# A change to a kernel

A Trainium2 kernel in raw Bass. Each change is traced through the code before it is run; then its result is given, and at the end why.

## The inputs

From the reference program:

~~~python
D_MODEL = 1024
BATCH = 1
SEQ = 128
DEPTH = 2
DEC_BATCH = 1
DEC_SEQ = 256
PAST_LEN = 128
GRID_W = 64
N_HEADS = 8
N_KV_HEADS = 4
HEAD_DIM = 64
KV_GROUP = N_HEADS // N_KV_HEADS
ROPE_THETA = 10000.0
Q_BLOCK = 128
ATTN_Q_W = N_HEADS * HEAD_DIM
ATTN_KV_W = N_KV_HEADS * HEAD_DIM
GMLP_GROUPS = 4
GMLP_CHUNK = 128
GMLP_GROUP_W = 128
GMLP_W = GMLP_GROUPS * GMLP_GROUP_W
DN_HEADS = 4
DN_DK = 128
DN_DV = 128
DN_W = DN_HEADS * DN_DV
DN_CHUNK = 64
CONV_K = 5
N_DIR = 2
N_BRANCH = 3
BRANCH_W = 512
IN_SIZES = (ATTN_Q_W, ATTN_KV_W, ATTN_KV_W, GMLP_W, GMLP_W, 3 * DN_W, N_DIR * DN_HEADS, N_DIR * DN_HEADS, DN_W, N_BRANCH * D_MODEL)
IN_W = sum(IN_SIZES)
FFN_DIM = 2816
N_EXPERTS = 8
TOP_K = 2
EXPERT_DIM = 1408
N_MOD = 6
EPS = 1e-6
kernel_name = 'hybrid_diffusion_prefix_trunk_step'
~~~

The reference program's inputs, by name, type and shape:

~~~text
x_prompt: float32 [1, 128, 1024]
x_sample: float32 [1, 256, 1024]
cache_attn_k: float32 [1, 2, 128, 4, 64]
cache_attn_v: float32 [1, 2, 128, 4, 64]
state_delta: float32 [1, 2, 2, 4, 128, 128]
c: float32 [1, 1024]
c_ctx: float32 [1024]
ada_w: float32 [2, 1024, 6144]
ada_b: float32 [2, 6144]
norms: float32 [2, 4, 1024]
w_in: float32 [2, 1024, 7184]
qk_norm: float32 [2, 2, 64]
gmlp_norm: float32 [2, 512]
gmlp_ws: float32 [2, 4, 128, 128]
gmlp_bs: float32 [2, 4, 128]
dn_conv: float32 [2, 5, 1536]
dn_a_log: float32 [2, 2, 4]
dn_dt_bias: float32 [2, 2, 4]
dn_norm: float32 [2, 128]
w_branch: float32 [2, 3, 512, 1024]
w_out: float32 [2, 1024, 1024]
ffn_w_gate: float32 [1, 1024, 2816]
ffn_w_up: float32 [1, 1024, 2816]
ffn_w_down: float32 [1, 2816, 1024]
moe_router: float32 [1, 1024, 8]
moe_w_gate: float32 [1, 8, 1024, 1408]
moe_w_up: float32 [1, 8, 1024, 1408]
moe_w_down: float32 [1, 8, 1408, 1024]
~~~

## The kernel

This version passes the check below. Parts that the changes do not touch are left out, as marked.

~~~python
import math
from contextlib import ExitStack
import numpy as np
import concourse.bass as bass
from concourse import mybir
F32 = mybir.dt.float32
F32R = mybir.dt.float32r
BF16 = mybir.dt.bfloat16
U32 = mybir.dt.uint32
I32 = mybir.dt.int32
ALU = mybir.AluOpType
ACT = mybir.ActivationFunctionType
AX = mybir.AxisListType
P = 128
D = 1024
KT = D // P
# ... lines 17 to 23 left out
CHUNK = 64
CONV_K = 5
FFN = 2816
NE, ED = 8, 1408
EPS = 1e-6
TOP_K, SLOTS = 2, P
SIDE, REST = 64, 6
VISITS = ((0, None), (1, 0), (None, 1), (2, 2), (None, 3), (3, None))
N_SIDE = 1 + max(s for _, s in VISITS if s is not None)
N_FIX = NE - sum(item is None for item, _ in VISITS)
FIRST = 1 + max(item for item, _ in VISITS if item is not None)
MAX_ITEMS = N_FIX + REST
NI = MAX_ITEMS + 1 + N_SIDE * SIDE // SLOTS
# ... lines 37 to 47 left out
FG, FE = FFN // P, ED // P
C_QA, C_KA, C_U, C_V, C_DN, C_BA, C_Z, C_GATE = 0, 512, 1024, 1536, 2048, 3584, 3600, 4112
NSLOT = 4
SLOT = 4096
# ... lines 52 to 55 left out
T_QKV, T_BA, T_A, T_BT, T_UV, T_G, T_Z = 0, 12, 13, 19, 20, 26, 50
# ... lines 57 to 121 left out
def build(nc, cst_d, x_prompt, x_sample, cache_k, cache_v, state_in, c, c_ctx, ada_w, ada_b, norms, w_in, qk_norm,
# ... lines 123 to 125 left out
    with ctx:
# ... lines 127 to 138 left out
        H = sb_at("hT", KT * TOK)
# ... lines 140 to 146 left out
        rows = sb("rowsT", 64 + 96 + 24 + 120)
        modv = sb("modv", DEPTH * 96)
        sm = sb("small", SMALL)
        def v3(ap, a):
            return ap.rearrange("p (a b) -> p a b", a=a)
# ... lines 152 to 162 left out
        ident, inclL, inclU, same, ones = (cst[:, i * P:(i + 1) * P] for i in range(5))
# ... lines 164 to 205 left out
        CH = slice(0, CHUNK), slice(CHUNK, P)
        def lane_bank(b, x, half=0):
# ... lines 208 to 257 left out
        xslots, yslots = (nc.dram_tensor(n, (NI * SLOTS, D), F32, kind="Internal").ap() for n in ("xslots", "yslots"))
        xg_hi, xg_lo = (v3(gt_split(f"xg_{p}", KT * SLOTS), KT) for p in ("hi", "lo"))
        ehid_hi, ehid_lo = (v3(gt_split(f"ehid_{p}", FE * SLOTS), FE) for p in ("hi", "lo"))
        ehid, esg = gt(512), gt(512)
        ytok, xs = gt(D), gt(D)
        side_y = gt(512)
# ... lines 264 to 266 left out
        before, item = v3(route[:, 2 * P:2 * P + NE * NE], NE), route[:, 2 * P + NE * NE:2 * P + NE * NE + NI]
# ... lines 268 to 284 left out
        side_x, side_ht = v3(H[:, 0:SIDE * KT], KT), v3(H[:, 512:512 + SIDE * FE], FE)
        side_h, side_sg, side_xs = H[:, 1216:1472], H[:, 1472:1728], H[0:SIDE, 1728:1728 + D]
# ... lines 287 to 318 left out
        banks = ctx.enter_context(nc.psum_tensor("bank", [P, 8 * 512], F32))
        B = [banks[:, 512 * i:512 * (i + 1)] for i in range(8)]
# ... lines 321 to 323 left out
        S = {n: sem(n) for n in PER}
        (cst_in, mask_in, rows_in, x_in, bf_ok, rt_mm, rt_ev, side_out, sc_ok, ada_mm, ada_ev, ada_t, ada_cp, mod_ok, lw_in, cache_in, parked,
         unparked, kv_out, st_out, st_in, y_out, gu_g, gu_u, gu_s, gu_f, gu_hi, gu_h, w_hi, w_lo, down_mm, rl_mm, rl_e, ht_mm, ht_ev, route_in,
         ots_full, mw_hi, mv_lo, th_mm, hh_ok, hl_ok, ga_lo, mg_mm, msg_ok, mh_ok, ga_mm, ga_ev, dn_mm, yt_ok,
         route_ok, s_zero, zero_out, rows0, rows1, rows2, xs_in, ys_out, y_a, y_s, xo_ev, sp_turn, act_step, dve_step, pool_step) = (sem(n) for n in (
            "cst_in mask_in rows_in x_in bf_ok rt_mm rt_ev side_out sc_ok ada_mm ada_ev ada_t ada_cp mod_ok lw_in cache_in parked "
            "unparked kv_out st_out st_in y_out gu_g gu_u gu_s gu_f gu_hi gu_h w_hi w_lo down_mm rl_mm rl_e ht_mm ht_ev route_in "
            "ots_full mw_hi mv_lo th_mm hh_ok hl_ok ga_lo mg_mm msg_ok mh_ok ga_mm ga_ev dn_mm yt_ok "
            "route_ok s_zero zero_out rows0 rows1 rows2 xs_in ys_out y_a y_s xo_ev sp_turn act_step dve_step pool_step").split())
        H_BANK = (0, 1, 3, 4, 5, 7)
        moved = (rows0, rows1, rows2)
# ... lines 335 to 342 stand in the diff
            n_item, n_side = VISITS[v + 1] if v + 1 < len(VISITS) else (FIRST, None)
            rows_v = ["rows"] if n_side is not None else []
            hidden_v = [(side_v, b) for b in range(3)] if side_v is not None else []
            turns += hidden_v[0:2] + [("rows", n_side)] * len(rows_v) + hidden_v[2:] if item_v is None else hidden_v + [("rows", n_side)] * len(rows_v)
        def side_bank(s, b):
            alone = [item for item, x in VISITS if x == s][0] is None
            return B[((0, 1, 0) if alone else (4, 5, 4))[b]]
        def side_cols(b, y):
            return 256 if b < M_BLK - 1 or y == 0 else b_width(b) - 256
        def side_pieces(b):
            n = side_cols(b, 1)
            return [(slice(0, P), slice(0, n))] + ([(CH[0], slice(n, 256))] if n < 256 else [])
        def turned(*key):
            return FG + turns.index(key) + 1
        def side_done(s, j):
# ... lines 358 to 363 stand in the diff
            return sum(s is not None for _, s in VISITS[:v])
        def rows_in_by(v):
            n_item, n_side = following(v)
            items = [x for x, _ in VISITS[1:v + 1] + ((n_item, n_side),) if x is not None]
            sides = [x for _, x in VISITS[1:v + 1] + ((n_item, n_side),) if x is not None]
            return 16 * len(items) + 16 * len(sides)
        def visit_of(i):
            return VISITS.index([x for x in VISITS if x[0] == i][0]) if isinstance(i, int) and i < FIRST else i + NE - N_FIX
# ... lines 372 to 393 left out
        M_GU, M_DN, M_SLOT = 6, 4, 5
# ... lines 395 to 455 left out
        def ff_rows(u):
            return range(4 * u, min(4 * u + 4, FG))
# ... lines 458 to 461 left out
        def ff_parts(j):
            u = at_ring("ff", j)
            r0, h0 = slot(u) * SLOT, slot(u + 1) * SLOT
            n, parts = (KT * 256, 2) if j < FF_GU else (len(ff_rows(j - FF_GU)) * D, 1)
            return [(ring[:, r0 + g * n:r0 + (g + 1) * n], ringS[:, h0 + g * n:h0 + (g + 1) * n],
                     ringS[:, r0 + g * n:r0 + (g + 1) * n]) for g in range(parts)]
# ... lines 468 to 470 left out
        for v, (item_v, s) in enumerate(VISITS):
            ahead_v = [(following(v)[1], j) for j in range(2)] if wide_next(v) else []
            if item_v is None:
                slots += [(s, j) for j in range(M_GU + M_DN - 1)] + ahead_v[0:1] + [(s, M_GU + M_DN - 1)] + ahead_v[1:2]
            else:
                slots += ([(s, j) for j in range(2, M_GU + M_DN)] if s is not None else []) + ahead_v
        def m_place(j, split=False):
            if j % M_SLOT == M_SLOT - 1:
# ... lines 479 to 494 stand in the diff
        def m_tiles(j, h):
            k0 = sum(M_PART[j][:h])
            return range(k0, k0 + M_PART[j][h])
# ... lines 498 to 506 left out
        def m_used(eng, j, h, i):
            if j < M_GU:
                eng.wait_ge(mg_mm, G_IT * i + parts_to(j) + h + 1)
            else:
                eng.wait_ge(dn_mm, D_IT * i + parts_to(j, M_GU) + h + 1)
        def m_last(j):
            return len(M_PART[j]) - 1
        def m_upper(act, j, h, i):
            if h == 0:
                act.wait_ge(m_sem(j), m_full(j, visit_of(i)))
            nc.scalar.activation(m_half(w_upper[j % 2], j, h), m_half(m_place(j), j, h), ACT.Copy).then_inc(mw_hi, 1)
        def m_lower(eng, op, j, h, i, done):
            eng.wait_ge(mw_hi, M_IT * i + parts_to(j) + h + 1)
            op.tensor_tensor(m_half(m_place(j, True), j, h), m_half(m_place(j), j, h), m_half(w_upper[j % 2], j, h).bitcast(F32),
                             ALU.subtract).then_inc(done, 1)
        def m_split(pe, j, h, i):
            pe.wait_ge(mv_lo, M_IT * i + parts_to(j) + h + 1)
        def m_dmas(j):
            return 2 if j < M_GU else 1
        def m_sem(j):
            return ots_full if j % M_SLOT == M_SLOT - 1 else s_slot[slot(U_MOE + j % M_SLOT)]
# ... lines 528 to 534 left out
        def _(sp):
            def load(unit, dst, src):
                sp.dma_start(dst, src).then_inc(s_slot[slot(unit)], 16)
# ... lines 538 to 540 left out
            for u, (kind, *at) in enumerate(order):
# ... lines 542 to 562 left out
                elif kind == "w":
# ... lines 564 to 566 left out
                    elif i < 18:
                        n0 = 256 * (i - 14)
                        src = w_branch[layer, :, :, n0:n0 + 256].rearrange("b (k p) n -> p (b k) n", p=P)
                        load(u, wslot(u, 12, 256), src)
                    else:
                        n0 = 512 * (i - 18)
                        load(u, wslot(u, KT, 512), w_out[layer, :, n0:n0 + 512].rearrange("(k p) n -> p k n", p=P))
                elif kind in ("ff_hi", "w_hi"):
                    continue
                elif at[0] < FF_GU:
                    d = ring[:, slot(u) * SLOT:(slot(u) + 1) * SLOT].rearrange("p (g k n) -> p g k n", g=2, k=KT)
                    n0 = 256 * at[0]
                    load(u, d[:, 0], ffn_g[0, :, n0:n0 + 256].rearrange("(k p) n -> p k n", p=P))
                    load(u, d[:, 1], ffn_u[0, :, n0:n0 + 256].rearrange("(k p) n -> p k n", p=P))
# ... lines 581 to 583 left out
            def moe_load(e, j):
                ex = slice(0, 1) if e is None else bass.ds(e, 1)
                g, k, n = m_shape(j)
                r = slice(P * m_first(j), P * (m_first(j) + k))
                d = m_view(m_place(j), j)
                if j < M_GU:
                    n0 = 512 * (j // 2)
                    for g, w in enumerate((moe_g, moe_u)):
# ... lines 592 to 600 stand in the diff
            def store_out(i):
                for half in range(2):
                    sp.wait_ge(yt_ok, 2 * i + half + 1)
                    sp.dma_start(slot_rows(yslots, i)[:, 512 * half:512 * (half + 1)], ytok[:, 512 * half:512 * (half + 1)]).then_inc(ys_out, 16)
            def side_load(s):
                r0 = SIDE0 + SIDE * s
                sp.dma_start(side_xs, xslots[r0:r0 + SIDE, :]).then_inc(xs_in, 16)
            def rows_load(v):
                n_item, n_side = following(v)
# ... lines 610 to 612 left out
                if n_side is not None:
                    if n_side:
                        sp.wait_ge(side_t, turned("rows", n_side - 1))
                    side_load(n_side)
            def used_in(v, j):
                item, s = VISITS[v]
                if item is None:
                    sp.wait_ge(side_mm, side_done(s, j))
# ... lines 621 to 665 left out
            for t in range(NT):
                sp.wait_ge(xo_ev, t + 1)
                dst = y_prompt[0] if t == 0 else y_sample[0, (t - 1) * P:t * P, :]
                sp.dma_start(dst, yrow[0][:, t]).then_inc(y_out, 16)
            sp.wait_ge(y_out, 16 * NT)
        @block.gpsimd
        def _(pool):
# ... lines 673 to 684 left out
            for layer in range(DEPTH):
                wait(pool, "xk", layer, 0)
                for dst, src in ((v3(baw, KT), w_in[layer, :, C_BA:C_BA + 16].rearrange("(k p) n -> p k n", p=P)),
# ... lines 688 to 692 left out
                    pool.dma_start(dst, src).then_inc(lw_in, 16)
# ... lines 694 to 765 left out
            for t in range(NT):
                for j in range(TOP_K):
                    pool.indirect_dma_start(xslots, row_at(t, j), h2tok[:, t], None).then_inc(moved[t], 16)
            n_items = pool.value_load(table[0:1, NI:NI + 1], min_val=N_FIX, max_val=MAX_ITEMS)
# ... lines 770 to 780 stand in the diff
            for t in range(NT):
                for j in range(TOP_K):
                    pool.indirect_dma_start(yrow[j][:, t], None, yslots, row_at(t, j)).then_inc(moved[t], 16)
            pool.wait_ge(unparked, 16 * DEPTH)
# ... lines 785 to 787 left out
        def _(pe):
            mm = nc.tensor.matmul
            def tr(out, in_):
                return nc.tensor.transpose(out, in_, ident)
# ... lines 792 to 884 left out
            for layer in range(DEPTH):
# ... lines 886 to 910 left out
                def row_sums():
# ... lines 912 to 915 left out
                    last.then_inc(S["dst"], 1)
# ... lines 917 to 922 left out
                for j in range(8):
                    if j >= 3:
                        wait(pe, "qkn", layer, j - 1)
                    mm(B[(2, 3, 7)[j % 3]][:, 0:COUT], ident[0:8, j:j + 1].to_broadcast([8, P]), dsq[0:8, 0],
                       start=True, stop=True).then_inc(S["dst"], 1)
# ... lines 928 to 956 left out
                for half in range(2):
                    wait(pe, "kvt_ev", layer, 4 + half)
                    for a in range(2):
                        for n in range(2):
                            src = (kcache if n else qkv[:, 0, 512:768]) if half == 0 else qkv[:, 1 + n, 512:768]
# ... lines 962 to 1155 left out
                for m in range(8):
# ... lines 1157 to 1163 left out
                    raw, low = raw_unit(layer, i), raw_unit(layer, i, True)
# ... lines 1165 to 1236 left out
                if layer == 0:
# ... lines 1238 to 1247 left out
                    for u in range(FF_DN):
# ... lines 1249 to 1253 left out
                        for t in range(NT):
                            if u == 0 and t == NT - 1:
                                pe.wait_ge(gu_h, FG)
# ... lines 1257 to 1267 left out
                else:
# ... lines 1269 to 1306 left out
                    def product(outs, j, h, x_hi, x_lo, n_k):
                        hi, lo = m_view(w_upper[j % 2], j), m_view(m_place(j, True), j)
                        for q in m_tiles(j, h):
                            k = m_first(j) + q
                            for g, out in enumerate(outs):
                                mm(out, x_hi[:, k], hi[:, q, g], start=k == 0, stop=False)
                                mm(out, x_hi[:, k], lo[:, q, g], start=False, stop=False)
                            for g, out in enumerate(outs):
                                last = mm(out, x_lo[:, k], hi[:, q, g], start=False, stop=k == n_k - 1)
                        return last
                    def side_slot(v, j):
                        item, s = VISITS[v]
                        pe.wait_ge(m_sem(j), m_full(j, v))
                        if j == 0:
# ... lines 1321 to 1344 stand in the diff
                        for m in range(2):
                            part = CH[0] if P * m >= side_cols(b, 1) else slice(0, P)
                            n = part.stop
                            last = nc.tensor.transpose(side_bank(s, b)[:, P * m:P * m + n], side_h[part, P * m:P * (m + 1)], ident[part, 0:n])
                        last.then_inc(side_t, 1)
                    def next_rows(v):
                        n_item, n_side = following(v)
                        pe.wait_ge(xs_in, rows_in_by(v))
# ... lines 1353 to 1361 stand in the diff
                        for j in range(M_GU + M_DN):
                            side_slot(v, j)
                            if j in (2, 4):
# ... lines 1365 to 1370 stand in the diff
                    def turn_hidden(b, i):
                        pe.wait_ge(mh_ok, M_BLK * i + b + 1)
                        if b == 2:
                            pe.wait_ge(hl_ok, M_BLK * i + 1)
                        for m in range(b_width(b) // P):
                            last = tr(B[TURN_BANK[b]][:, m * P:(m + 1) * P], ehid[:, m * P:(m + 1) * P])
                        last.then_inc(th_mm, 1)
                    def main_visit(i, v=None, s=None):
                        for j in range(M_GU):
                            b = j // 2
# ... lines 1381 to 1390 stand in the diff
                            if j in (2, 4):
                                turn_hidden(b - 1, i)
                            if s is not None:
                                if j % 2 == 0:
                                    side_turn(s, b)
                                side_slot(v, j + 2)
                        if v is not None:
                            next_rows(v)
                        else:
                            pe.wait_ge(xs_in, rows_in_by(len(VISITS) - 1) + 16 * (i - FIRST + 1))
# ... lines 1401 to 1411 stand in the diff
                                side_slot(v + 1, j - M_GU - 2)
                    for v, (item_v, side_v) in enumerate(VISITS):
                        if item_v is None:
# ... lines 1415 to 1419 left out
                    with pe.Fori(FIRST, n_items) as i:
                        main_visit(i)
                if at["n4"]:
# ... lines 1423 to 1429 stand in the diff
            go = nc.scalar.activation
            link = linker(act, act_step)
            def copy(out, in_):
                return go(out, in_, ACT.Copy)
            act.wait_ge(rt_ev, 5)
            go(scP[:, :, 0:2], rows[:, 160:176].rearrange("p (s k) -> p k s", s=2), ACT.Silu).then_inc(sc_ok, 1)
# ... lines 1436 to 1444 left out
            def row_copies(layer, idx, qs, bank):
                for q in qs:
                    wait(act, "gr_mm", layer, 4 * idx + q + 1)
                    copy(gain_rows[idx][:, q // 2, 512 * (q % 2):512 * (q % 2 + 1)], B[bank[q]][:, :]).then_inc(S["gr_ev"], 1)
            def h_upper(layer, idx, split=True):
                act.wait_ge(mod_ok, 4 * layer + 2 * idx + 1)
                for k in range(0, KT, 2):
# ... lines 1452 to 1456 left out
                    if split:
                        for i, made in enumerate(("h_a", "h_d")):
                            wait(act, made, layer, 4 * idx + k // 2 + 1)
                            copy(hT_hi[:, k + i], hT[:, k + i]).then_inc(S["h_hi"], 1)
            def upper_w(layer, i, m):
# ... lines 1462 to 1472 left out
                copy(upper_block(layer, i, m), wblock(layer, i, m)).then_inc(S["w_up"], 1)
            def ff_upper(j, it=None, only=slice(0, 2)):
# ... lines 1475 to 1477 left out
                for raw, hi, _ in ff_parts(j)[only]:
                    copy(hi, raw).then_inc(w_hi, 1)
            def ada_copy(n, b, buf):
                act.wait_ge(ada_mm, n + 1)
                copy(ada_rows(n, buf), B[ada_bank(n, b)][:, :]).then_inc(ada_ev, 1)
            for layer in range(DEPTH):
                at = ADA_AT[layer]
                def evac(n, out, func=ACT.Copy, width=512):
                    wait(act, "proj_mm", layer, n + 1)
                    src = B[token_bank(n)] if T_A <= n < T_G or n >= T_Z else feature_bank(n)
                    go(out, src[:, 0:width], func).then_inc(S["proj_ev"], 1)
# ... lines 1489 to 1503 left out
                copy(ba_hi, v3(baw, KT)).then_inc(S["w_up"], 1)
                wait(act, "pads", layer, 1)
                for j in range(12):
                    wait(act, "proj_mm", layer, j + 1)
                    copy(pre[:, j, 2:2 + CTX], feature_bank(j)[:, 0:CTX])
                    copy(pre[:, j, CTX + 6:CTX + 6 + LAT], feature_bank(j)[:, CTX:TOK]).then_inc(S["proj_ev"], 1)
# ... lines 1510 to 1513 left out
                copy(baT, feature_bank(T_BA)[0:16, 0:TOK]).then_inc(S["proj_ev"], 1)
# ... lines 1515 to 1517 left out
                for t in range(NT):
                    wait(act, "proj_mm", layer, T_A + t + 1)
                    for a in range(2):
                        src = B[token_bank(T_A + t)][:, 256 * a:256 * a + 256].rearrange("p (b c d) -> p b c d", b=2, c=2)
                        dst = qkv[:, t, 256 * a:256 * a + 256].rearrange("p (c b d) -> p b c d", b=2, c=2)
# ... lines 1523 to 1533 left out
                wait(act, "dst", layer, 1)
# ... lines 1535 to 1538 left out
                copy(ba, v3(B[0][:, 0:48], NT)).then_inc(S["proj_ev"], 1)
# ... lines 1540 to 1570 left out
                for i in range(6):
                    wait(act, "kvt_mm", layer, i + 1)
                    dst = vtok[:, i] if i < 3 else ktok[:, i - 3]
                    copy(dst, v3(B[2 + i][:, :], 4)).then_inc(S["kvt_ev"], 1)
                for i in range(6):
# ... lines 1576 to 1578 left out
                    elif i < 5:
                        copy(kTt[:, :, 256 * (i - 3):256 * (i - 2)], v3(B[2 + i][:, :], 2)).then_inc(S["tr_ev"], 1)
                    else:
                        copy(wsT, B[7][:, :]).then_inc(S["tr_ev"], 1)
                for t in range(NT):
                    wait(act, "b_t", layer, t + 1)
                    copy(oT[:, 1, :, t * P:(t + 1) * P], v3(B[5 + t][:, :], 4)).then_inc(S["b_ev"], 1)
                n_at = 4 * NT
                for i in range(n_at + 4):
# ... lines 1588 to 1600 left out
                    if 1 <= i <= n_at:
# ... lines 1602 to 1606 left out
                        copy(PTb[:, j % 2, :, 0:w], two(6, w)).then_inc(S["at_pt"], 1)
                    if i >= 7 and i % 4 == 3:
                        t = i // 4 - 1
                        wait(act, "at_ot", layer, t + 1)
                        copy(oT[:, 0, :, t * P:(t + 1) * P], v3(B[t % 2][:, :], 4)).then_inc(S["at_o"], 1)
# ... lines 1612 to 1619 left out
                for pair in range(3):
# ... lines 1621 to 1630 left out
                    for x in range(2):
                        copy(D_MT[x], lane_bank(4, x)).then_inc(S["d_we"], 1)
                    gates_of(pair, "turn")
                    for s in range(1, LAST + 1):
                        wait(act, "d_w", layer, 5 * pair + s)
                        for x in range(2):
                            copy(D_W[x], lane_bank(2, x)).then_inc(S["d_we"], 1)
# ... lines 1638 to 1640 left out
                    for half in range(2):
                        copy(D_KWs[:, :, :, CH[half]], kw_bank(half)).then_inc(S["d_uwe"], 1)
# ... lines 1643 to 1652 left out
                for t in range(NT):
                    wait(act, "oc_mm", layer, 3)
                    copy(oT[:, 2, :, t * P:(t + 1) * P], v3(B[2 + t][:, :], 4)).then_inc(S["oc_ev"], 1)
# ... lines 1656 to 1659 left out
                def split_unit(i):
# ... lines 1661 to 1663 left out
                    copy(wb_hi[(i - 15) % 2], raw_unit(layer, i)).then_inc(S["o_up"], 1)
                def split_out(name):
# ... lines 1666 to 1668 left out
                    copy(wo_upper(name), raw_unit(layer, i)[:, k0:k1]).then_inc(S["o_up"], 1)
                def split_merged(m):
                    wait(act, "br_ev", layer, m + 1)
                    copy(merged_hi[:, m], merged[:, m]).then_inc(S["o_up"], 1)
                sigmoids(0)
                wait(act, "oc_ev", layer, 3)
                for b in range(3):
                    copy(o_hi[:, 4 * b:4 * b + 4], oT[:, b]).then_inc(S["o_up"], 1)
# ... lines 1677 to 1738 left out
                else:
                    h_upper(layer, 1, False)
                    act.wait_ge(ht_mm, 2 * NT)
                    for n in range(2 * NT):
                        copy(h2tok[:, n // 2, 512 * (n % 2):512 * (n % 2 + 1)], B[H_BANK[n]][:, :]).then_inc(ht_ev, 1)
# ... lines 1744 to 1746 left out
                    def gathered(i):
                        for half in range(2):
                            act.wait_ge(ga_mm, 2 * i + half + 1)
                            copy(xg_hi[:, 4 * half:4 * half + 4], v3(B[4 + half][:, :], 4)).then_inc(ga_ev, 1)
                    def hidden_upper(b, i):
                        act.wait_ge(th_mm, M_BLK * i + b + 1)
                        n = b_width(b) // P
                        copy(ehid_hi[:, 4 * b:4 * b + n], v3(B[TURN_BANK[b]][:, 0:n * P], n)).then_inc(hh_ok, 1)
                    def gate_silu(b, i):
                        act.wait_ge(mg_mm, G_IT * i + parts_to(2 * b + 2))
                        n = b_width(b)
                        go(esg[:, 0:n], B[GU_BANK[b][0]][:, 0:n], ACT.Silu).then_inc(msg_ok, 1)
                    def ahead(j, h, i):
                        j2, i2 = (j + 2, i) if j + 2 < M_GU + M_DN else (j + 2 - M_GU - M_DN, i + 1)
# ... lines 1761 to 1771 stand in the diff
                            last = go(side_sg[ps, cs], side_bank(s, b)[ps, cs], ACT.Silu)
                        last.then_inc(side_s, 1)
                    def side_copy(s, b):
                        act.wait_ge(side_t, turned(s, b))
                        out, turned_b = side_ht[:, 4 * b:], v3(side_bank(s, b)[:, 0:2 * P], 2)
                        for y in range(2):
# ... lines 1778 to 1788 stand in the diff
                        side_silu(s, 0)
                        side_copy(s, 0)
                        side_silu(s, 1)
                        side_copy(s, 1)
# ... lines 1793 to 1805 stand in the diff
                        for b in range(M_BLK):
                            ahead(2 * b, 0, i)
                            ahead(2 * b, 1, i)
                            if b:
# ... lines 1810 to 1812 left out
                            if b < M_BLK - 1:
                                ahead(2 * b + 1, 0, i)
                                gate_silu(b, i)
                                ahead(2 * b + 1, 1, i)
                                if s is not None:
                                    side_silu(s, b + 1)
                        gate_silu(M_BLK - 1, i)
# ... lines 1820 to 1846 stand in the diff
                    gathered(0)
                    for v, (item_v, side_v) in enumerate(VISITS):
                        if item_v is None:
                            side_visit(v)
                        else:
                            item_upper(item_v, following(v)[0] is None, v, side_v)
                    act.wait_ge(route_ok, 5)
                    last_item = act.value_load(table[0:1, NI + 1:NI + 2], min_val=N_FIX - 1, max_val=MAX_ITEMS - 1)
                    with act.Fori(FIRST, last_item) as i:
                        item_upper(i, False)
# ... lines 1857 to 1863 stand in the diff
                act.wait_ge(moved[t], 64)
                go(yrow[0][:, t], yrow[0][:, t], ACT.Copy, scale=m8[:, 8 * t:8 * t + 1]).then_inc(y_a, 1)
            def sum_root(t):
                act.wait_ge(y_s, t + 1)
# ... lines 1868 to 1876 left out
        def _(dve):
# ... lines 1878 to 1888 left out
            for i, (lo, n) in enumerate(((0, 64), (64, 96), (160, 24), (184, 120))):
                dve.wait_ge(rt_mm, 4)
                v.tensor_copy(rows[:, lo:lo + n], B[0][:, i * P:i * P + n]).then_inc(rt_ev, 1)
# ... lines 1892 to 1894 left out
            def ada_take(n, b):
                layer, i = divmod(n, ADA_U)
                dve.wait_ge(ada_t, n + 1)
                dst = mod[:, layer].rearrange("p a k s -> p (a k) s")[:, 4 * i:4 * i + 4]
                v.tensor_tensor(dst, v3(B[ada_bank(n, b)][:, 0:8], 4), bc(adab[:, layer, 4 * i:4 * i + 4], 2), ALU.add).then_inc(ada_cp, 1)
# ... lines 1900 to 1911 left out
            def x_diag(layer, idx, t):
                wait(dve, "x_rt", layer, NT * idx + t + 1)
                link(v.reciprocal(xss[:, t:t + 1], xss[:, t:t + 1]))
                v.tensor_scalar(diag[:, t], ident, xss[:, t:t + 1], None, ALU.mult).then_inc(S["x_dg"], 1)
# ... lines 1916 to 1932 left out
            for layer in range(DEPTH):
# ... lines 1934 to 1969 left out
                for j in range(8):
                    wait(dve, "dst", layer, j + 2)
# ... lines 1972 to 2135 left out
                def low_part(name, out, raw, high):
                    wait(dve, "o_up", layer, O_UP.index(name) + 1)
                    v.tensor_tensor(out, raw, high.bitcast(F32), ALU.subtract).then_inc(S["o_lo"], 1)
# ... lines 2139 to 2184 left out
                def lower_parts(j, it=None, only=slice(0, 2)):
                    for g, (raw, hi, lo) in list(enumerate(ff_parts(j)))[only]:
                        dve.wait_ge(w_hi, ff_part(j, it, g))
                        v.tensor_tensor(lo, raw, hi.bitcast(F32), ALU.subtract).then_inc(w_lo, 1)
# ... lines 2189 to 2233 left out
                else:
# ... lines 2235 to 2321 left out
                    def side_gate(s, b):
                        dve.wait_ge(side_s, FG + M_BLK * s + b + 1)
# ... lines 2324 to 2327 left out
                    def side_visit(v_):
                        s = VISITS[v_][1]
                        i, n_side = following(v_)
# ... lines 2331 to 2335 left out
                    def hidden_lower(b, i):
                        dve.wait_ge(hh_ok, M_BLK * i + b + 1)
                        n = b_width(b) // P
                        ks = slice(4 * b, 4 * b + n)
                        v.tensor_tensor(ehid_lo[:, ks], v3(B[TURN_BANK[b]][:, 0:n * P], n), ehid_hi[:, ks].bitcast(F32),
                                        ALU.subtract).then_inc(hl_ok, 1)
                    def hidden_gate(b, i):
                        n = b_width(b)
                        dve.wait_ge(msg_ok, M_BLK * i + b + 1)
                        v.tensor_tensor(ehid[:, 0:n], B[GU_BANK[b][1]][:, 0:n], esg[:, 0:n], ALU.mult).then_inc(mh_ok, 1)
                    def half_lower(j, h, i, s=None):
                        if s is not None and h == 0:
                            dve.wait_ge(side_mm, side_done(s, j))
# ... lines 2349 to 2429 left out
~~~

## The check

Each version is built for the chip and then run in the instruction-level simulator with its race detector on. The run must end, and the outputs must be finite and agree with the reference within bounds. A version can fail by a data race, a semaphore race, a deadlock, NaN or inf, wrong values, a read of memory that it has not written, or a refusal by the build. The simulator fills memory that was never written with NaN and refuses most reads of bytes that still belong to an earlier tile.

## Change 1, to the kernel above

~~~diff
--- before.py
+++ after.py
@@ -335,8 +335,8 @@
         Y_BANK, T_BANK, ROW_BANK = (4, 6, 0), (2, 3, 4, 5), (6, 7, 4, 5)
         def y_of(t):
             return banks[:, 512 * Y_BANK[t]:512 * Y_BANK[t] + D]
-        GU_BANK, TURN_BANK, OUT_BANK = ((0, 1), (6, 7), (0, 1)), (2, 3, 2), (3, 2)
-        SIDE_ROWS, SIDE_DOWN = 6, (7, 6)
+        GU_BANK, TURN_BANK, OUT_BANK = ((0, 1), (6, 7), (0, 1)), (2, 3, 2), (3, 6)
+        SIDE_DOWN = 7
         side_mm, side_s, side_g, side_t, side_u, side_yt = gu_g, gu_s, gu_f, gu_u, gu_h, gu_hi
         turns = []
         for v, (item_v, side_v) in enumerate(VISITS):
@@ -358,6 +358,10 @@
             return FG + slots.index((s, j)) + 1
         def following(v):
             return VISITS[v + 1] if v + 1 < len(VISITS) else (FIRST, None)
+        def rows_bank(v):
+            return B[6 if VISITS[v][0] is None else 0]
+        def items_before(v):
+            return sum(item is not None for item, _ in VISITS[:v])
         def wide_next(v):
             return None not in following(v)
         def sides_before(v):
@@ -479,16 +483,16 @@
                 return (otS if split else OT)[:, 0:SLOT]
             k = slot(U_MOE + j % M_SLOT)
             return (ringS if split else ring)[:, k * SLOT:(k + 1) * SLOT]
-        M_PART = ((1, 1, 2), (2, 2), (2, 2), (2, 2), (2, 2), (2, 2), (3, 3), (3, 2), (3, 3), (3, 2))
+        M_PART = ((1, 1, 2), (2, 2), (2, 2), (2, 2), (2, 2), (2, 2), (2, 1), (2, 1), (2, 1), (1, 1))
         def parts_of(j):
             return range(len(M_PART[j]))
         def parts_to(j, first=0):
             return sum(len(M_PART[x]) for x in range(first, j))
         G_IT, D_IT, M_IT = parts_to(M_GU), parts_to(M_GU + M_DN, M_GU), parts_to(M_GU + M_DN)
         def m_shape(j):
-            return (2, 4, 512 if j < M_GU - 2 else 384) if j < M_GU else (1, 6 - j % 2, 512)
+            return (2, 4, 512 if j < M_GU - 2 else 384) if j < M_GU else (2, min(3, FE - 3 * (j - M_GU)), 512)
         def m_first(j):
-            return 4 * (j % 2) if j < M_GU else 6 * (j % 2)
+            return 4 * (j % 2) if j < M_GU else 3 * (j - M_GU)
         M_BLK = M_GU // 2
         def b_width(b):
             return m_shape(2 * b)[2]
@@ -592,9 +596,8 @@
                         src = w[0, ex, r, n0:n0 + n].rearrange("a (k p) n -> p (a k) n", p=P)
                         sp.dma_start(d[:, :, g], src).then_inc(m_sem(j), 16)
                 else:
-                    n0 = 512 * ((j - M_GU) // 2)
-                    src = moe_d[0, ex, r, n0:n0 + n].rearrange("a (k p) n -> p (a k) n", p=P)
-                    sp.dma_start(d[:, :, 0], src).then_inc(m_sem(j), 16)
+                    src = moe_d[0, ex, r, :].rearrange("a (k p) n -> p (a k) n", p=P)
+                    sp.dma_start(d.rearrange("p k g n -> p k (g n)"), src).then_inc(m_sem(j), 16)
             def slot_rows(x, i):
                 one = slice(i, i + 1) if isinstance(i, int) else bass.ds(i, 1)
                 return x.rearrange("(i p) n -> i p n", p=P)[one].rearrange("a p n -> p (a n)")
@@ -770,11 +773,10 @@
             for done in moved:
                 pool.wait_ge(done, 32)
             for s in range(N_SIDE):
-                pool.wait_ge(side_yt, FG + 2 * s + 2)
+                pool.wait_ge(side_yt, FG + s + 1)
                 r0 = SIDE0 + SIDE * s
-                dst = yslots[r0:r0 + SIDE, :].rearrange("p (h x n) -> x p h n", h=2, x=2)
                 for x in range(2):
-                    pool.dma_start(dst[x], v3(side_y[CH[x]], 2)).then_inc(side_out, 16)
+                    pool.dma_start(yslots[r0:r0 + SIDE, 512 * x:512 * (x + 1)], side_y[CH[x]]).then_inc(side_out, 16)
             pool.wait_ge(side_out, 32 * N_SIDE)
             pool.wait_ge(ys_out, 32 * n_items + 1)
             link(nc.gpsimd.tensor_tensor(place2, place2, place2, ALU.subtract))
@@ -1321,24 +1323,20 @@
                             pe.wait_ge(side_u, turned("rows", s))
                             if item is not None:
                                 pe.wait_ge(ga_lo, 2 * item + 2)
-                        if j in (4, 6):
-                            pe.wait_ge(side_u, turned(s, j // 2 - 2))
-                        if j == 7:
-                            pe.wait_ge(side_u, turned(s, 2))
-                        if j == 8 and s + 1 < N_SIDE:
-                            pe.wait_ge(side_u, turned("rows", s + 1))
+                        if j in (4, 6, 7, 8):
+                            pe.wait_ge(side_u, turned(s, max(0, j - 6)))
                         if j == 6 and s:
-                            pe.wait_ge(side_yt, FG + 2 * s)
+                            pe.wait_ge(side_yt, FG + s)
                         raw = m_view(m_place(j), j)
                         g, n_q, n = m_shape(j)
-                        half = (j - M_GU) // 2
-                        out = v3(side_bank(s, j // 2)[:, :], 2) if j < M_GU else v3(B[SIDE_DOWN[half]][:, 0:256], 1)
+                        out = v3(side_bank(s, j // 2) if j < M_GU else B[SIDE_DOWN], 2)
                         x, n_k = (side_x, KT) if j < M_GU else (side_ht, FE)
                         for q in range(n_q):
                             kt = m_first(j) + q
                             for y in range(2):
                                 w = side_cols(j // 2, y) if j < M_GU else 256
-                                last = mm(out[CH[y], :, 0:w], x[:, kt], raw[:, q, :, 256 * y:256 * y + w], start=kt == 0, stop=kt == n_k - 1)
+                                part = raw[:, q, :, 256 * y:256 * y + w] if j < M_GU else v3(raw[:, q, y], 2)
+                                last = mm(out[CH[y], :, 0:w], x[:, kt], part, start=kt == 0, stop=kt == n_k - 1)
                         last.then_inc(side_mm, 1)
                     def side_turn(s, b):
                         pe.wait_ge(side_g, FG + M_BLK * s + b + 1)
@@ -1353,9 +1351,12 @@
                         if n_item is not None:
                             for half in range(2):
                                 turn_rows(half)
-                        if n_side is not None:
+                    def next_side_rows(v):
+                        if following(v)[1] is not None:
+                            if VISITS[v][0] is None:
+                                pe.wait_ge(yt_ok, 2 * items_before(v))
                             for m in range(KT):
-                                last = nc.tensor.transpose(B[SIDE_ROWS][:, SIDE * m:SIDE * (m + 1)], side_xs[:, P * m:P * (m + 1)], ident[CH[0], CH[0]])
+                                last = nc.tensor.transpose(rows_bank(v)[:, SIDE * m:SIDE * (m + 1)], side_xs[:, P * m:P * (m + 1)], ident[CH[0], CH[0]])
                             last.then_inc(side_t, 1)
                     def side_visit(v):
                         s = VISITS[v][1]
@@ -1365,6 +1366,7 @@
                                 side_turn(s, j // 2 - 1)
                             if j == M_GU - 1:
                                 next_rows(v)
+                                next_side_rows(v)
                                 side_turn(s, M_BLK - 1)
                             if j >= M_GU + 2 and wide_next(v):
                                 side_slot(v + 1, j - M_GU - 2)
@@ -1381,10 +1383,12 @@
                             outs = [B[x][:, 0:b_width(b)] for x in GU_BANK[b]]
                             if j < 2:
                                 pe.wait_ge(ga_lo, 2 * i + j + 1)
+                            if j == 2 and (v is None or v):
+                                pe.wait_ge(yt_ok, 2 * i)
                             if j == 2 and v is None:
-                                pe.wait_ge(side_yt, FG + 2 * N_SIDE)
+                                pe.wait_ge(side_yt, FG + N_SIDE)
                             elif j == 2 and sides_before(v):
-                                pe.wait_ge(side_yt, FG + 2 * sides_before(v))
+                                pe.wait_ge(side_yt, FG + sides_before(v))
                             for h in parts_of(j):
                                 m_split(pe, j, h, i)
                                 product(outs, j, h, xg_hi, xg_lo, KT).then_inc(mg_mm, 1)
@@ -1401,11 +1405,13 @@
                             for half in range(2):
                                 turn_rows(half)
                         turn_hidden(M_BLK - 1, i)
+                        if v is not None:
+                            next_side_rows(v)
                         for j in range(M_GU, M_GU + M_DN):
-                            pe.wait_ge(hl_ok, M_BLK * i + (2 if j == M_GU else M_BLK))
+                            pe.wait_ge(hl_ok, M_BLK * i + min(j - M_GU + 1 if j > M_GU else 2, M_BLK))
                             for h in parts_of(j):
                                 m_split(pe, j, h, i)
-                                product([B[OUT_BANK[(j - M_GU) // 2]][:, :]], j, h, ehid_hi, ehid_lo, FE).then_inc(dn_mm, 1)
+                                product([B[x][:, :] for x in OUT_BANK], j, h, ehid_hi, ehid_lo, FE).then_inc(dn_mm, 1)
                             if s is not None and j < M_GU + 2:
                                 side_slot(v, j + 2)
                             elif v is not None and j >= M_GU + 2 and wide_next(v):
@@ -1423,7 +1429,7 @@
                     ada_units(at["n4"], 2, ada_buf)
                     pe.wait_ge(ada_cp, at["n4"][-1] + 1)
             pe.wait_ge(mod_ok, 4 * DEPTH)
-            for q, b in enumerate((0, 1, 6, 7)):
+            for q, b in enumerate((0, 1, 5, 7)):
                 gain_row(DEPTH - 1, 5, q // 2, q % 2, b)
         @block.scalar
         def _(act):
@@ -1761,11 +1767,11 @@
                         m_used(act, j, next((x for x in parts_of(j) if m_end(j2, h) <= m_end(j, x)), m_last(j)), i)
                         m_upper(act, j2, h, i2)
                     def out_half(half, i):
-                        act.wait_ge(dn_mm, D_IT * i + parts_to(M_GU + 2 * half + 2, M_GU))
+                        act.wait_ge(dn_mm, D_IT * i + D_IT)
                         copy(ytok[:, 512 * half:512 * (half + 1)], B[OUT_BANK[half]][:, :]).then_inc(yt_ok, 1)
-                    def side_rows(s):
+                    def side_rows(v, s):
                         act.wait_ge(side_t, turned("rows", s))
-                        copy(side_x, v3(B[SIDE_ROWS][:, :], KT)).then_inc(side_u, 1)
+                        copy(side_x, v3(rows_bank(v)[:, :], KT)).then_inc(side_u, 1)
                     def side_silu(s, b):
                         act.wait_ge(side_mm, side_done(s, 2 * b + 1))
                         for ps, cs in side_pieces(b):
@@ -1778,11 +1784,11 @@
                             n = side_cols(b, y) // P
                             last = copy(out[:, 2 * y:2 * y + n], turned_b[:, 0:n, SIDE * y:SIDE * (y + 1)])
                         last.then_inc(side_u, 1)
-                    def side_half(s, half):
-                        act.wait_ge(side_mm, side_done(s, M_GU + 2 * half + 1))
-                        if s and half == 0:
+                    def side_outs(s):
+                        act.wait_ge(side_mm, side_done(s, M_GU + M_DN - 1))
+                        if s:
                             act.wait_ge(side_out, 32 * s)
-                        copy(side_y[:, 256 * half:256 * (half + 1)], B[SIDE_DOWN[half]][:, 0:256]).then_inc(side_yt, 1)
+                        copy(side_y, B[SIDE_DOWN][:, :]).then_inc(side_yt, 1)
                     def side_visit(v):
                         s = VISITS[v][1]
                         i, n_side = following(v)
@@ -1793,13 +1799,14 @@
                         side_silu(s, 2)
                         gathered(i)
                         if n_side is not None:
-                            side_rows(n_side)
+                            side_rows(v, n_side)
                         side_copy(s, 2)
                         act.wait_ge(dn_mm, D_IT * i)
-                        for half in range(2):
-                            side_half(s, half)
-                            for h in parts_of(half):
-                                m_upper(act, half, h, i)
+                        for h in parts_of(0):
+                            m_upper(act, 0, h, i)
+                        side_outs(s)
+                        for h in parts_of(1):
+                            m_upper(act, 1, h, i)
                     def item_upper(i, last, v=None, s=None):
                         if s is not None:
                             side_silu(s, 0)
@@ -1820,27 +1827,23 @@
                         ahead(M_GU - 1, 0, i)
                         hidden_upper(M_BLK - 1, i)
                         ahead(M_GU - 1, 1, i)
-                        if s is not None:
-                            side_half(s, 0)
                         n_item, n_side = following(v) if v is not None else (i + 1, None)
                         if n_item is not None:
                             gathered(n_item)
                         if n_side is not None:
-                            side_rows(n_side)
+                            side_rows(v, n_side)
                         for j in range(M_GU, M_GU + 2):
                             for h in parts_of(j + 2):
                                 ahead(j, h, i)
                         if s is not None:
-                            side_half(s, 1)
+                            side_outs(s)
                         act.wait_ge(ys_out, 32 * i + 1)
-                        out_half(0, i)
                         if not last:
-                            for h in parts_of(0):
-                                ahead(M_GU + 2, h, i)
-                        out_half(1, i)
-                        if not last:
-                            for h in parts_of(1):
-                                ahead(M_GU + 3, h, i)
+                            for j in (M_GU + 2, M_GU + 3):
+                                for h in parts_of(j + 2 - M_GU - M_DN):
+                                    ahead(j, h, i)
+                        for half in range(2):
+                            out_half(half, i)
                     for j in range(2):
                         for h in parts_of(j):
                             m_upper(act, j, h, 0)
@@ -1857,7 +1860,7 @@
                     item_upper(last_item, True)
                     break
             link(go(vss, vss, ACT.Sqrt, bias=eps1, scale=0.0))
-            for q, b in enumerate((0, 1, 6, 7)):
+            for q, b in enumerate((0, 1, 5, 7)):
                 wait(act, "gr_mm", DEPTH - 1, 4 + q + 1)
                 copy(grow[:, q // 2, 512 * (q % 2):512 * (q % 2 + 1)], B[b][:, :]).then_inc(S["gr_ev"], 1)
             def scaled(t):
~~~

### Trace

1. Hunks in order.
- `OUT_BANK` (3,2)→(3,6); `SIDE_DOWN` becomes bank 7 alone; `SIDE_ROWS` goes.
- New `rows_bank` (B6 in a side-only visit, else B0) and `items_before`.
- `M_PART`, `m_shape`, `m_first`: down units 6..9 become k-slices of full 1024-column width.
- `moe_load`: one DMA of full rows.
- Pool: waits `side_yt` FG+s+1 and stores two 512-column halves.
- `side_slot`: new `side_u` waits, one bank, two column halves on two partition halves.
- `next_side_rows` split out of `next_rows`, with a `yt_ok` wait.
- `main_visit`: `yt_ok` wait at j==2, new `side_yt` counts, rows after the last turn, new `hl_ok` values, two outputs per product.
- Final gain rows: bank 6→5 on PE and ACT.
- ACT: `out_half` waits for the whole down pass; `side_outs` replaces `side_half`; `ahead` moves before `out_half`.

2. Shapes. FE=11. Units 6..9 start at k 0,3,6,9 with 3,3,3,2 tiles; the new `M_PART` rows sum to 3,3,3,2. A unit takes at most 2·3·512=3072 elements, under SLOT=4096. There are still two parts per unit, so D_IT stays 8 and M_IT is unchanged. The load source is `[p, k, 1024]` and the destination `p k (g n)` is `[p, k, 1024]`, one DMA as `m_dmas` expects. The merge needs g next to n, which the index names in `"p k g n -> p k (g n)"` and the uses `hi[:, q, g]` give; the body of `m_view` is left out.

3. Side down matmul. `out = v3(B[SIDE_DOWN], 2)` is [128,2,256]. For y, `out[CH[y], :, 0:256]` covers 64 partitions and 512 columns; `raw[:, q, y]` viewed by 2 is [128,2,256]. So partitions 0–63 hold output columns 0–511 and 64–127 hold 512–1023. Pool stores `side_y[CH[x]]` to `512 * x:512 * (x + 1)`: the same placement. Does the second `start` at kt=0 wipe the first group? The Trainium skill's PSUM page puts the clearing at bank × written quadrants; y=0 writes quadrants 0,1 and y=1 quadrants 2,3, so neither clears the other.

4. Hidden readiness. Main j=6 uses k 0..2 and waits `hl_ok` 3i+2; j=7 uses k 3..5 with 3i+2; j=8 uses k 6..8 with 3i+3; j=9 waits 3i+3. Blocks hold tiles 0–3, 4–7, 8–10, so each wait covers its tiles. The side waits are j=6 turned(s,0), j=7 turned(s,1), j=8 turned(s,2), covering the same tiles.

5. In a main visit the old j==7 wait on turned(s,2) also came before `next_rows`. Can `turn_rows` now write B4 while ACT still copies side block 2 out of B4? Side banks 4,5,4 apply to v=1 and v=3. Their followers are (None,1) and (None,3), so `if n_item is not None` is false and no rows are turned there. The next B4 write is in v=2 or v=4, after slot 8 waited for turned(s,2). In side-only visits the banks are B0,B1,B0; slots 7 and 8 wait for both copies before the following main visit writes B0/B1.

6. Bank 6. Main down writes it at j=6; its earlier content, gate block 1, was read before `mh_ok` 3i+2, awaited by `turn_hidden(1)` at j=4. `out_half(1)` reads it. The next writers are main j=2, behind `yt_ok` 2i, and side rows in v=2, behind `yt_ok` 2·`items_before(2)`=4, which is items 0 and 1 finished. Row copying from B6 in v=2 is covered by `turned("rows", 2)` in the ahead slot (3,0), before v=3 reaches j=2. v=4 has no following side. At v=0 the wait is skipped and no earlier item exists.

7. Bank 3 is both TURN_BANK[1] and output half 0. j=6 waits `hl_ok` 3i+2, so block 1 is read out first. The next `turn_hidden(1)` is at j=4, after the `yt_ok` wait at j=2. Bank 2 now holds only turns; j=8's `hl_ok` 3i+3 precedes its reuse by the next item.

8. Bank 0 for side rows in v=0,1,3. Block 2's gate used B0. `turn_hidden(2)` waits for `mh_ok` 3i+3, which follows `gate_silu(2)`, so B0 has been read. After the transposes, `side_slot(v+1, 0)` waits on `turned("rows", s)` before B0 is used again, whether by side_bank or by the next item. The order of `side_t` in an item visit is hidden 0,1,2 then rows; in a side-only visit 0,1,rows,2. Both match `turns`.

9. Bank 7. Side slot 6 in a main visit is at j=4, after `turn_hidden(1)` confirmed the up block was read. Its next use: v=2 slot 6 waits FG+1; v=3 j=2 waits FG+2; v=3 slot 6 FG+2; v=4 FG+3; v=5 and the loop FG+4. `side_outs` adds one per side, giving those values. `side_y` reuse waits `side_out` 32·s, and Pool adds 32 per side.

10. Deadlock by the new ACT order? For item 0, ACT does uppers of units 0 and 1 of item 1, then `out_half`. Item 1 on PE reaches j=2 needing `yt_ok` 2; ACT needs only PE's item-0 units 8, 9 and SP's loads. Could SP hold the load of unit 1 behind `store_out(i)`? Its ordering lines are left out. The earlier ACT order already required unit 0 ahead of the second half of `store_out(i)`; unit 1 reuses unit 6's slot, which is freed before the down pass ends. Nothing printed makes a cycle.

11. Side-only ACT order in v=2: `m_upper(0)`, `side_outs`, `m_upper(1)`. PE's slots 8, (3,0), 9 need rows copied, `ga_lo` and loads, all served earlier on ACT or by SP/DVE. v=2's `yt_ok` 4 comes from `item_upper(1)`, ahead on ACT. No cycle.

12. Final gain rows now in B5. The last item turns rows into B4/B5, and ACT `gathered(i+1)` reads B5. ACT then makes unit 8's upper part, whose lower part PE's unit 8 awaits through `mv_lo`; so PE passes j=8 after the ACT read. DVE's read behind `ga_lo` sits in left-out lines; whether it precedes unit 8's lower part there is not printed. Leaving B6 avoids racing the last `out_half(1)`.

13. Weighing. Step 10 (SP order) and step 12 (DVE order) rest partly on unseen lines; neither shows a fault. The riskiest new access is output half 1 in bank 6, closed by `pe.wait_ge(yt_ok, 2 * i)` and the `items_before` wait. The forecast is a pass, with deadlock or a race on B5 as the residual risks.

Verdict before the run: it passes the check (chance of passing: 77 in 100).

### Result

The version passed the check. It also gave the right result on a Trainium2 chip.

## Why change 1 passed

A near version failed with a data race:

~~~text
PsumBankConflict: PSUM bank conflict (core 0): Activation READ(bank) and the earlier PE WRITE(bank) both use PSUM bank 6, partitions 0-31, and nothing orders them: the earlier instruction is PE instruction #10442 and engine Activation is only synchronized with PE instructions through #10432.
Prior Instruction I-12393 :  PE Matmult out=[dt.float32@bank_set+3200:[[4096, 128], [1, 128]]] in=[dt.float32@cst_set:[[1006, 128], [1, 128]], dt.float32@modv_set+179:[[192, 128], [0, 128]]] start_tensor_calc=True stop_tensor_calc=True tile_size=(128, 128) tile_position=(0, 0) 
[cut]
~~~

From that version to this one:

~~~diff
--- before.py
+++ after.py
@@ -1430,5 +1430,5 @@
                     pe.wait_ge(ada_cp, at["n4"][-1] + 1)
             pe.wait_ge(mod_ok, 4 * DEPTH)
-            for q, b in enumerate((0, 1, 6, 7)):
+            for q, b in enumerate((0, 1, 5, 7)):
                 gain_row(DEPTH - 1, 5, q // 2, q % 2, b)
         @block.scalar
@@ -1861,5 +1861,5 @@
                     break
             link(go(vss, vss, ACT.Sqrt, bias=eps1, scale=0.0))
-            for q, b in enumerate((0, 1, 6, 7)):
+            for q, b in enumerate((0, 1, 5, 7)):
                 wait(act, "gr_mm", DEPTH - 1, 4 + q + 1)
                 copy(grow[:, q // 2, 512 * (q % 2):512 * (q % 2 + 1)], B[b][:, :]).then_inc(S["gr_ev"], 1)
~~~

The easiest place to break is the end of PE's stream. Changing `OUT_BANK` from `(3, 2)` to `(3, 6)` moves output half 1 to bank 6, and the last `out_half(1, i)` reads `B[OUT_BANK[half]]` after `dn_mm` alone. PE's `yt_ok` waits stand before a later item or a side's rows; after the last item there is none, and `pe.wait_ge(mod_ok, 4 * DEPTH)` orders nothing with that read. So no gain row at the end of PE's stream may use bank 6 without a wait for that read.

`for q, b in enumerate((0, 1, 5, 7))` keeps to this. On ACT, `gathered(n_item)` reads bank 5 before the upper parts of units 8 and 9, and PE needs the lower parts made from those.

The near version's tuple was (0, 1, 6, 7). Its PE write goes to `bank_set+3200`, which is 6·512+128, with a stride-0 `modv` operand: a gain row. The Activation read is likely `out_half(1)` of the last item, known to follow PE only through #10432. In the older kernel bank 6 was safe: OUT_BANK was (3, 2) and bank 6's gate block had been read before `mh_ok`. The rule, that two engines on one bank and quadrant need an order, is in the Trainium skill's PSUM page and in the message.

The trace in hindsight. The forecast was right. Step 12 decided it: it traced the gain rows into B5, ordered ACT's read through unit 8, and said that leaving B6 "avoids racing the last out_half(1)", which is the fault of the near version. 

Step 10 rested on the left-out SP order and step 12 on the left-out DVE read of B5; the pass settles both for the checker, and the right result on the chip agrees. Step 13 named the `yt_ok` waits as the closing lines. They protect bank 6 between visits, but not after the last item, where the choice of bank does the work.

To carry over. When a change moves an output to another PSUM bank, list every later writer of that bank up to the end of the program, and check that each waits for the last evacuation or uses another bank; waits inside the item loop that count only the earlier items' evacuations do not cover the last item's.
